# A change to a kernel

A Trainium2 kernel in raw Bass. Each change is traced through the code before it is run; then its result is given, and at the end why.

## The inputs

From the reference program:

~~~python
D_MODEL = 1024
BATCH = 1
SEQ = 512
DEPTH = 1
GRID_W = 64
CTX_LEN = 256
HG_HEADS = 4
HG_DK = 128
HG_DV = 128
HG_KEY = HG_HEADS * HG_DK
HG_VAL = HG_HEADS * HG_DV
HG_CHUNK = 64
ATT_HEADS = 8
ATT_KV_HEADS = 2
ATT_HEAD_DIM = 64
ATT_GROUPS = ATT_HEADS // ATT_KV_HEADS
ATT_Q = ATT_HEADS * ATT_HEAD_DIM
ATT_KV = ATT_KV_HEADS * ATT_HEAD_DIM
Q_BLOCK = 128
ROPE_AXIS_DIM = ATT_HEAD_DIM // 2
ROPE_THETA = 10000.0
N_EXPERTS = 16
EC_CAPACITY_FACTOR = 2
EXPERT_FF = 1024
IN_SPLITS = (HG_KEY, HG_KEY, HG_KEY, HG_VAL, HG_VAL, ATT_Q, ATT_KV, ATT_KV, D_MODEL, D_MODEL)
IN_COLS = 3 * HG_KEY + 2 * HG_VAL + ATT_Q + 2 * ATT_KV + 2 * D_MODEL
N_MOD = 6
NORM_EPS = 1e-6
HEAD_DIM = 64
N_ATTN_HEADS = 8
N_KV_GROUPS = 2
HEADS_PER_GROUP = N_ATTN_HEADS // N_KV_GROUPS
ATTN_WIDTH = N_ATTN_HEADS * HEAD_DIM
CONV_WIDTH = D_MODEL - ATTN_WIDTH
KV_WIDTH = N_KV_GROUPS * HEAD_DIM
N_BRANCH = 3
CMP_BLOCK = 32
CMP_STRIDE = 16
CMP_HIDDEN = 4 * HEAD_DIM
SEL_BLOCK = 64
WINDOW = 512
def setup_inputs(seed=0):
    out = dict(first_inputs(seed))
    for name, value in second_inputs(seed + 1).items():
        if name != "x":
            out[name + "_2"] = value
    return out
def setup_inputs(seed=0):
    import zlib
    import numpy as np
    out = dict(_drawn_inputs(seed))
    spreads = {}
    factors = {'ctx': 4.917,
     'b_mod': 3.23,
     'hg_norm_g': 3.653,
     'q_norm_g': 8.0,
     'k_norm_g': 8.0,
     'g_mix_norm_2': 3.026,
     'g_q_2': 8.0,
     'g_k_2': 8.0,
     'b_cmp1_2': 8.0,
     'b_cmp2_2': 30.916,
     'g_out_2': 4.507,
     'g_ffn_norm_2': 4.195}
    for name, (base, spread) in spreads.items():
        noise = np.random.default_rng([zlib.crc32(name.encode()), seed]).standard_normal(out[name].shape)
        drawn = base * np.exp(spread * noise) if base else spread * noise
        out[name] = __import__('jax').numpy.asarray(drawn.astype(out[name].dtype))
    for name, factor in factors.items():
        out[name] = (out[name] * factor).astype(out[name].dtype)
    return out
~~~

## The kernel

This version passes the check below. Parts that the changes do not touch are left out, as marked.

~~~python
import itertools
from contextlib import ExitStack
import numpy as np
import concourse.bass as bass
from concourse import mybir
F32 = mybir.dt.float32
F32R = mybir.dt.float32r
U8 = mybir.dt.uint8
U32 = mybir.dt.uint32
ALU = mybir.AluOpType
ACT = mybir.ActivationFunctionType
AX = mybir.AxisListType.X
NS = 8
LEVELS = [64, 32, 16, 8, 4, 2, 1]
EPS = 1e-6
# ... lines 16 to 21 stand in the diff
class Signal:
    def __init__(self, sem):
        self.sem, self.n, self.at, self.known, self.total = sem, 0, {}, False, 0
    def up(self, key=None):
        self.n += 1
        if key is not None:
            assert self.at.get(key, self.n) == self.n, key
            self.at[key] = self.n
        return 1
    def also(self, key):
        self.at[key] = self.n
    def __getitem__(self, key):
        return self.sem, self.at[key] if self.known else 1
    @property
    def last(self):
        return self.sem, self.n
    @property
    def end(self):
        return self.sem, self.total if self.known else 1
class Silent:
    def __getattr__(self, name):
        return self
    def __call__(self, *args, **kwargs):
        return self
class Area:
    def __init__(self, nc, lo, hi):
        self.nc, self.at, self.hi = nc, lo, hi
    def take(self, name, shape, dt=F32):
        words = -(-int(np.prod(shape[1:])) * mybir.dt.size(dt) // 4)
        words = -(-words // 8) * 8
        assert self.at + words <= self.hi, (name, self.at + words - self.hi)
        t = self.nc.alloc_sbuf_tensor_at(name, list(shape), dt, offset=BASE + 4 * self.at)
        self.at += words
        return t.ap()
class Ring:
    FIRST = (0, 6, 2, 0, 4, 3)
# ... lines 58 to 62 left out
        self.slots, self.value, self.before, self.free = [], [], [], {}
# ... lines 64 to 161 left out
def program(nc, d, out):
# ... lines 163 to 220 left out
    xT, sq, rinv = top.take("xT", [128, 8, 512]), top.take("sq", [128, 2, 512]), top.take("rinv", [128, 512])
# ... lines 222 to 252 left out
    rr2 = m9.take("rr2", [128, 32])
# ... lines 254 to 274 left out
    cN, rm, cT, eps = sq[:, 0, :], sq[:, 1, :], ss[:, 0:4], ss[:, 7:8]
    spare = ss[:, 6:7]
# ... lines 277 to 301 left out
    def bank(key):
        b, n = where.get(key, (0, 2))
        return PS[:, 512 * b:512 * (b + n)]
# ... lines 305 to 326 left out
    pe_sel, act_sel, dve_sel = signal("pe_sel"), signal("act_sel"), signal("dve_sel")
# ... lines 328 to 374 left out
    def pe(T):
        every, six = Banks(0, 8), Banks(0, 6)
        def turn(dst, src, k=128):
            return T.transpose(dst, src, ident[0:k, 0:k])
# ... lines 379 to 765 left out
        def router():
# ... lines 767 to 773 left out
            b = pool.take(T, "square", act_moe["rms"])
            T.wait_ge(*dve_moe["sums"])
            for i in range(4):
                mm = T.matmul(b[:, 8 * i:8 * i + 8], rinv[:, 128 * i:128 * i + 128], ones[:, 0:8], start=True, stop=True)
# ... lines 778 to 789 left out
            for n, (src, h) in enumerate(((gv, 0), (ifl, 0), (gr, 1), (ifl, 1))):
                for e2 in range(2):
                    mm = T.matmul(b[64 * e2:64 * e2 + 64, 8 * n:8 * n + 8], src, ident[0:64, 32 * h + e2:32 * h + 16:2],
# ... lines 793 to 888 left out
        def select():
            early, pool, four = Banks(0, 8), Banks(4, 8), Banks(0, 4)
            T.wait_ge(*dve_sec["qn", 1])
            for i in range(4):
                b = early.take(T, ("q2T", i), act_sel["q2T", i])
# ... lines 894 to 896 left out
            for v, src in enumerate((ksw, kww)):
                b = early.take(T, ("k2T", v), act_sel["k2T", v])
                for i in range(4):
                    mm = turn(b[:, 128 * i:128 * i + 128], src[:, i, 0:128])
                mm.then_inc(pe_sel.sem, pe_sel.up(("k2T", v)))
            b = early.take(T, "vc2", act_sel["rinv"])
            for k in range(4):
                T.wait_ge(*act_sel["vc2", k])
                T.matmul(b, ones, sq[:, k % 2, :], start=(k == 0), stop=(k == 3)) \
                    .then_inc(pe_sel.sem, pe_sel.up(("vc2", k)))
            T.wait_ge(*dve_sel["blk"])
            b = early.take(T, "hdk", act_sel["hdk"])
# ... lines 909 to 917 left out
            T.wait_ge(*act_sel["k2T", 1])
            T.wait_ge(*act_sel["dist"])
            T.wait_ge(*pool_sec["slopes"])
            def scores(m):
                i, j, v = sel_steps[m]
                nk = 128 * (i + 1)
                b = four.take(T, ("s2", m), act_sel["e", m], 2)
# ... lines 925 to 932 left out
            def compress1():
                b = pool.take(T, "hdn", act_sel["hdn"])
                T.wait_ge(*act_sel["hdk"])
# ... lines 936 to 938 left out
            def compress2():
                T.wait_ge(*act_sel["hdn"])
                for v in range(2):
                    b = pool.take(T, ("kc", v), dve_sel["kc", v])
# ... lines 943 to 947 left out
            def compress3():
                b = pool.take(T, "kcT", act_sel["kcT"])
                T.wait_ge(*dve_sel["kcn"])
                turn(b[:, 0:32], kcm[:, 0, :], 32).then_inc(pe_sel.sem, pe_sel.up("kcT"))
            def c_scores(i):
                T.wait_ge(*act_sel["kcT"])
                b = pool.take(T, ("cs", i), dve_sel["cs", i], 2)
# ... lines 955 to 960 left out
            def c_turn(i):
                b = pool.take(T, ("cpT", i), dve_sel["cpT", i], 2)
                T.wait_ge(*dve_sel["cp", i])
# ... lines 964 to 966 left out
            def turn2(m):
                i, j, v = sel_steps[m]
                T.wait_ge(*dve_sel["sc", m])
                for g in range(2):
                    b = pool.take(T, ("pT2", m, g), (dve_sel if v * g else act_sel)["pT", m, g])
# ... lines 972 to 974 left out
            def values2(m):
                i = sel_steps[m][0]
                b = pool.take(T, ("o2", i), dve_sel["mx", i])
                T.wait_ge(*dve_sel["cpT", i])
# ... lines 979 to 982 left out
                for v, vt in enumerate((ksw, kww)):
                    T.wait_ge(*act_sel["pT", m - 1 + v, 1 - v])
                    if v:
                        T.wait_ge(*dve_sel["pT", m, 1])
# ... lines 987 to 992 left out
            def square2(i):
                b = pool.take(T, ("tot2", i), dve_sel["tot", i] if i else act_sel["rms2", 0])
                T.wait_ge(*act_sel["sqa", i])
# ... lines 996 to 1002 left out
        def ffn():
# ... lines 1004 to 1006 left out
            for n, (key, *_) in enumerate(ffn_chunks):
                if key[0] == "wo2":
# ... lines 1009 to 1013 left out
                    if t == 7:
                        pool = Banks(0, 8)
                        for i in range(4):
                            for q in range(2):
                                if (i, q) == (1, 0):
                                    total3(total, 1)
                                if (i, q) == (2, 1):
                                    b = pool.take(T, "sum3", act_ffn["rinv"])
# ... lines 1022 to 1128 left out
    def load_rows(E, first, n, done):
        at = [0, 0]
        for i, (t, name, k) in enumerate(((0, "c", 8), (0, "c_ctx", 8), (0, "norm1_g", 8), (0, "norm2_g", 8),
# ... lines 1132 to 1135 left out
            src = d[name].rearrange("(r p) -> r p", p=128)
            if first <= i < first + n and name == "g_out_2":
                E.dma_start(rows[at[t]:at[t] + 4, t, :].rearrange("j (g e) -> j g e", g=2),
                            d[name][0:512].rearrange("(g j e) -> j g e", g=2, e=64)).then_inc(done, 16)
                E.dma_start(rows[at[t] + 4:at[t] + 8, t, :], src[4:8]).then_inc(done, 16)
            elif first <= i < first + n:
                E.dma_start(rows[at[t]:at[t] + k, t, :], src).then_inc(done, 16)
            at[t] += k
    def act(A):
# ... lines 1145 to 1150 left out
        def inverse_root(to, src, scale, s, key, bias=None):
            A.activation(to, src, ACT.Ln, bias=eps if bias is None else bias, scale=scale).then_inc(s.sem, s.up())
            A.wait_ge(*s.last)
            A.activation(to, to, ACT.Exp, scale=-0.5).then_inc(s.sem, s.up(key))
        def setup():
# ... lines 1156 to 1164 left out
            def root(a, z):
                A.wait_ge(*dve_in["ms", a])
                A.activation(ss[:, a:z], ss[:, a:z], ACT.Sqrt).then_inc(s.sem, s.up(("rms", a)))
            def tokens(k):
                A.wait_ge(*pe_in["hx", k])
                A.activation(hT[:, k, 256:768], bank(("hx", k)), ACT.Identity, bias=modc[:, k, 0:1],
# ... lines 1171 to 1180 left out
            root(2, 6)
# ... lines 1182 to 1187 left out
            root(0, 2)
            A.wait_ge(*dve_in["lb"])
            A.activation(lbt[:, 1:3, :], lbt[:, 1:3, :], ACT.Exp).then_inc(s.sem, s.up("lb"))
# ... lines 1191 to 1195 left out
            for k in range(8):
                A.wait_ge(*pe_in["hc", k | 1])
                b = bank(("hc", k & 6))[:, 256 * (k % 2):256 * (k % 2) + 256]
                for to, key in ((hT[:, k, 0:256], "hc"), (hSc[:, k, :], "hic")):
                    A.activation(to, b, ACT.Identity, bias=modc[:, k, 1:2], scale=A1[:, 1, k:k + 1]) \
                        .then_inc(s.sem, s.up((key, k)))
        def qkv():
            s = act_in
            def root(name, n):
                A.wait_ge(*dve_in["ms", name])
                A.activation(rr[:, 0:n], rr[:, 0:n], ACT.Sqrt).then_inc(s.sem, s.up(("rms", name)))
# ... lines 1207 to 1211 left out
            root("q", 32)
# ... lines 1213 to 1218 left out
            root("k", 12)
# ... lines 1220 to 1227 left out
        def attention():
            s = act_att
            def scores(u):
# ... lines 1231 to 1234 left out
                for g in range(2):
                    c = A.activation(pb[n % 2][:, g, 384 * kh:384 * kh + 384], bank(("s", u))[:, 512 * g:512 * g + 384], ACT.Exp,
                                     bias=st[:, n % 2, 0, kh, g:g + 1], accum_out=st[:, n % 2, 1, kh, g:g + 1])
                c.then_inc(s.sem, s.up(("e", u)))
            def scale(n):
                A.wait_ge(*dve_att["gap", n])
                A.activation(st[:, n % 2, 3], st[:, n % 2, 3], ACT.Exp).then_inc(s.sem, s.up(("gap", n)))
# ... lines 1242 to 1265 left out
        def prepare(q):
# ... lines 1267 to 1303 left out
            A.activation(LF, LF, ACT.Ln).then_inc(s.sem, s.up(("ln", q)))
# ... lines 1305 to 1315 left out
            if r == 0:
                A.wait_ge(*dve_scan["l6", q])
                A.activation(LF, LF, ACT.Exp).then_inc(s.sem, s.up(("lf", q)))
            else:
                A.wait_ge(*dve_scan["gg", q])
                A.activation(LF, GG, ACT.Exp).then_inc(s.sem, s.up(("lf", q)))
# ... lines 1322 to 1325 left out
            if r == 0:
                A.activation(qe, GG[:, :, 256:768], ACT.Exp).then_inc(s.sem, s.up(("x1", q)))
            else:
                A.wait_ge(*dve_scan["x1", q])
                A.activation(qe, qe, ACT.Exp).then_inc(s.sem, s.up(("x1", q)))
            A.activation(dec, dec, ACT.Exp).then_inc(s.sem, s.up(("dec", q)))
# ... lines 1332 to 1334 left out
        def combine(q):
            s = act_scan
            hp, r = divmod(q, 2)
            def level(l):
                if l < 7:
                    A.wait_ge(*pool_scan["x", q, l])
                    A.activation(Xs[l % 2], Xs[l % 2], ACT.Exp).then_inc(s.sem, s.up(("x", q, l)))
# ... lines 1342 to 1362 left out
        def mix():
# ... lines 1364 to 1405 left out
                        A.dma_start(xk, d["x"].rearrange("(t p) n -> p t n", p=128)).then_inc(s_x2, 16)
                else:
                    t = key[1]
                    A.wait_ge(*dve_mix["y", t])
                    if t >= 4:
                        A.wait_ge(*pe_mix["sums", 0])
                    A.activation(sqs[t % 4], xT[:, t, :], ACT.Square).then_inc(s.sem, s.up(("sqy", t)))
                    if t == 1:
                        A.wait_ge(s_fold, 16)
                        A.dma_start(fine, foldd.rearrange("x (p k) -> p x k", k=8)).then_inc(s_fold, 16)
            for h in range(2, 4):
                A.activation(sq1[:, h - 2, :], oT[:, h, :], ACT.Square).then_inc(s.sem, s.up(("sq", h)))
            copy_hi(wRg, mix_chunks, 5)
            gate(0)
            gate(1)
            gated(0)
            gate(2)
            gated(1)
            gate(3)
            copy_hi(wRg, mix_chunks, 6)
            for h in range(2, 4):
                A.wait_ge(*pe_mix["hn", h])
                inverse_root(sq1[:, h - 2, :], bank(("hn", h))[:, 0:512], 1.0 / 128, s, ("hn", h))
            copy_hi(wRg, mix_chunks, 7)
            branch_gate(0, 0)
            branch_gate(0, 1)
            gated(2)
            copy_hi(wR1, mix_chunks, 8)
            branch_gate(0, 2)
            gated(3)
            copy_hi(wR1, mix_chunks, 9)
            branch_gate(0, 3)
            for n in range(10, len(mix_chunks) + 1):
                if n < len(mix_chunks):
                    copy_hi(wR1, mix_chunks, n)
# ... lines 1441 to 1447 stand in the diff
            inverse_root(rinvc, bank("square")[:, 0:32].rearrange("p (i x) -> p i x", x=8)[:, :, 0], 1.0 / (32 * 1024), s, "rms")
            A.wait_ge(*dve_moe["lg"])
            A.activation(lgt, lgt, ACT.Exp).then_inc(s.sem, s.up("lg"))
            for i in range(4):
                for q in range(2):
                    A.wait_ge(*pe_moe["h2k", i, q])
                    A.activation(by_eight(h2k[:, i, :], q), bank(("h2k", i, q)).rearrange("t (p k) -> t k p", k=8), ACT.Copy,
                                 scale=rinvc[:, i:i + 1]).then_inc(s.sem, s.up(("h2k", i, q)))
                A.wait_ge(*s.last)
                A.dma_start(h2d[128 * i:128 * i + 128, :], h2k[:, i, :]).then_inc(s_h2, 16)
            A.dma_start(iot, d["k_iota"].rearrange("(a b) -> a b", a=2).partition_broadcast(128)).then_inc(s_iot, 16)
            A.wait_ge(*dve_moe["gv"])
            A.copy(gr, gv[:, ::-1]).then_inc(s.sem, s.up("gr"))
            A.wait_ge(s_fold, 32)
        def experts():
            s = act_moe
            def expert_in(p):
                for q in range(2):
                    A.wait_ge(*pe_moe["xe", p, q])
                    for k in range(4 * q, 4 * q + 4):
                        c = A.activation(xeT[:, k, p % 2, :], bank(("xe", p, q))[:, 128 * (k % 4):128 * (k % 4) + 128],
                                         ACT.Identity, bias=fine[:, 1, k:k + 1], scale=fine[:, 0, k:k + 1])
                        if k % 2:
                            c.then_inc(s.sem, s.up(("xeT", p, k // 2)))
                    s.also(("xe", p, q))
            expert_in(0)
            for p in range(8):
                A.wait_ge(*pe_moe["gate", p, 3])
                if p:
                    A.wait_ge(*pe_moe["hT", p - 1, 1])
                A.activation(hid, bank(("moe", "gate", p)).rearrange("t (p k) -> t k p", k=8), ACT.Sigmoid) \
                    .then_inc(s.sem, s.up(("sig", p)))
                if p < 7:
                    expert_in(p + 1)
                for hf in range(2):
# ... lines 1483 to 1494 left out
                A.activation(squares2[k % 6], xT[:, k, :], ACT.Square).then_inc(s.sem, s.up(("sq", k)))
                if k == 3:
                    A.wait_ge(*pe_moe["down", 7, 3])
                    copy_hi(wR2, sec_chunks, 0)
        def second():
            s = act_sec
            def after(key):
                name = {0: ("k", 0), 1: ("k", 1), 2: ("q", 0), 3: ("q", 1)}.get(key[1]) if key[0] == "conv" else None
                if name:
                    m = {"k": 8, "q": 16}[name[0]]
                    A.wait_ge(*dve_sec["ms", name])
                    A.activation(rr2[:, 0:m], rr2[:, 0:m], ACT.Sqrt).then_inc(s.sem, s.up(("rms", name)))
                if key[0] in ("kv", "q", "kw") and key[1] == 6:
                    if key[0] == "q":
                        A.wait_ge(*dve_sec["raw", 1])
                        for v in range(2):
                            for g in range(2):
                                src = kcv[64 * g:64 * g + 64, v, :]
                                A.dma_start(shA[0:64, 2 * v + g, :], src).then_inc(s_sh, 16)
                                A.dma_start(shA[64:128, 2 * v + g, 0:511], src[:, 1:512]).then_inc(s_sh, 16)
                        A.dma_start(wc2, d["w_cmp2_2"].rearrange("v (k p) n -> p v k n", p=128)).then_inc(s_k2, 16)
                        A.dma_start(dist, d["k_dist"]).then_inc(s_k2, 16)
                        A.dma_start(cb, d["k_cb"]).then_inc(s_k2, 16)
                        A.dma_start(cmk, d["k_cm"]).then_inc(s_k2, 16)
                    if key[0] == "kv":
                        A.wait_ge(*dve_sec["cT"])
                    for i in range(4):
                        b, sc = bank((key[0], "tile", i)), cT[:, i:i + 1]
                        A.wait_ge(*pe_mm[key, i])
                        if key[0] == "kv":
                            c = A.activation(ksw[:, i, :], b[:, 0:256], ACT.Copy, scale=sc)
                        elif key[0] == "q":
                            c = A.activation(q2[:, i, :].rearrange("p (j g e) -> p g j e", g=2, e=64),
                                             b[:, 0:512].rearrange("p (g j e) -> p g j e", g=2, e=64), ACT.Copy, scale=sc)
                        else:
# ... lines 1530 to 1535 stand in the diff
                    copy_hi(wR2, sec_chunks, n)
                if n == 2:
                    A.wait_ge(*dve_sec["rm"])
                    A.activation(rinv, bank(("sum2", 0))[:, 0:512], ACT.Ln, bias=eps, scale=1.0 / (32 * 1024)) \
                        .then_inc(s.sem, s.up("lnr"))
                    A.wait_ge(*dve_sec["total"])
                    A.activation(cN, cN, ACT.Ln).then_inc(s.sem, s.up())
                    A.wait_ge(*s.last)
                    A.activation(cN, cN, ACT.Exp, scale=-0.5).then_inc(s.sem, s.up("cN"))
                    A.activation(rinv, rinv, ACT.Exp, scale=-0.5).then_inc(s.sem, s.up("rinv"))
# ... lines 1546 to 1551 stand in the diff
                A.wait_ge(*pe_sel["q2T", i])
                A.copy(q2T[:, :, 128 * i:128 * i + 128], bank(("q2T", i)).rearrange("p (j q) -> p j q", j=4)) \
                    .then_inc(s.sem, s.up(("q2T", i)))
            for v in range(2):
                A.wait_ge(*pe_sel["k2T", v])
                A.copy(kT2[:, v, :], bank(("k2T", v))).then_inc(s.sem, s.up(("k2T", v)))
            for k in range(4):
                if k >= 2:
                    A.wait_ge(*pe_sel["vc2", k - 2])
                A.activation(sq[:, k % 2, :], vc[:, k, :], ACT.Square).then_inc(s.sem, s.up(("vc2", k)))
            A.wait_ge(s_k2, 64)
            A.copy(distR, dist).then_inc(s.sem, s.up("dist"))
            A.wait_ge(*pe_sel["vc2", 3])
            inverse_root(rinv, bank("vc2")[:, 0:512], 1.0 / 512, s, "rinv")
            A.wait_ge(*pe_sel["hdk"])
            A.copy(hdk, bank("hdk")[:, 0:256]).then_inc(s.sem, s.up("hdk"))
            def scores(m):
                nk = 128 * (sel_steps[m][0] + 1)
                if m >= 4:
                    A.wait_ge(*pe_sel["pT", m - 4, 1])
                A.wait_ge(*dve_sel["max", m])
                for g in range(2):
                    c = A.activation(p2[m % 4][:, g, 0:nk], bank(("s2", m))[:, 512 * g:512 * g + nk], ACT.Exp,
                                     bias=st2[:, m % 4, 0, g:g + 1], accum_out=st2[:, m % 4, 1, g:g + 1])
                c.then_inc(s.sem, s.up(("e", m)))
            def compress1():
                A.wait_ge(*pe_sel["hdn"])
                for hh in range(2):
                    for v in range(2):
                        o = 128 * hh + 64 * v
# ... lines 1582 to 1590 stand in the diff
            def c_exp(i):
                A.wait_ge(*dve_sel["cd", i])
                A.activation(cp[:, :, 0:31], cp[:, :, 0:31], ACT.Exp).then_inc(s.sem, s.up(("ce", i)))
            def turn2(m):
                i, j, v = sel_steps[m]
                if i < 3 and j + v == 0:
                    A.wait_ge(*pe_sel["o", i + 1])
                for g in range(2 - v):
                    A.wait_ge(*pe_sel["pT", m, g])
                    A.copy(pT2[v][:, 0:i + 1, g, j, :],
                           bank(("pT2", m, g))[:, 0:128 * i + 128].rearrange("p (c q) -> p c q", q=128)) \
                        .then_inc(s.sem, s.up(("pT", m, g)))
            def values2(m):
                i = sel_steps[m][0]
                A.wait_ge(*pe_sel["o", i])
                if i < 2:
                    A.wait_ge(*pe_sel["tot", i + 2])
                A.activation(sq[:, i % 2, :], bank(("o2", i)), ACT.Square).then_inc(s.sem, s.up(("sqa", i)))
# ... lines 1609 to 1616 stand in the diff
                    A.wait_ge(*dve_sel["conv"])
                    conv_hi((4, 5))
                    A.wait_ge(*pe_sel["pT", 29, 1])
                    copy_hi(wR3, ffn_chunks, 0)
                else:
                    conv_hi((6, 7))
                    A.wait_ge(*dve_sel["tot", 1])
                    A.activation(rinv[:, 128:512], rinv[:, 128:512], ACT.Ln).then_inc(s.sem, s.up())
                    A.wait_ge(*s.last)
                    A.activation(rinv[:, 128:512], rinv[:, 128:512], ACT.Exp, scale=-0.5).then_inc(s.sem, s.up("rinv1"))
            def conv_hi(ks):
                for k in ks:
                    A.copy(hR3[:, 0, k - 4], mixT[:, k, :]).then_inc(act_ffn.sem, act_ffn.up(("mR", k)))
            select_order(scores, compress1, compress2, compress3, lambda i: None, c_exp, lambda i: None, lambda i: None,
                         lambda i: None, drain, turn2, values2, square2)
        def ffn():
            s = act_ffn
            for n in range(len(ffn_chunks) + 1):
                if 0 < n < len(ffn_chunks):
                    copy_hi(wR3, ffn_chunks, n)
                if n == 0:
                    A.wait_ge(*dve_sel["n2"])
                    for k in range(4):
                        A.copy(hR3[:, 0, k + 4], mixT[:, k, :]).then_inc(s.sem, s.up(("mR", k)))
                    continue
                key = ffn_chunks[n - 1][0]
                if key[0] == "wo2":
                    t = key[1]
                    A.wait_ge(*dve_ffn["x4", t])
                    if t >= 4:
                        A.wait_ge(*pe_ffn["sums", 0])
                    A.activation(squares3[t % 4], xT[:, t, :], ACT.Square).then_inc(s.sem, s.up(("sq", t)))
                    A.activation(xR3[:, 0, t], xT[:, t, :], ACT.Copy, scale=colA[:, 56 + t:57 + t]) \
                        .then_inc(s.sem, s.up(("h4", t)))
                    if t == 7:
                        A.wait_ge(*dve_ffn["mR", 7])
                        for i in range(4):
                            for q in range(2):
                                if (i, q) == (2, 0):
                                    A.wait_ge(*pe_ffn["sum3"])
                                    inverse_root(rinv, bank("sum3")[:, 0:512], 1.0 / (32 * 1024), s, "rinv")
# ... lines 1658 to 1669 left out
        def head_norms():
            for h in range(2):
                yield
                A.wait_ge(*pe_scan["hn", h])
                A.activation(dg, bank(("hn", h))[:, 0:512], ACT.Ln, bias=eps, scale=1.0 / 128) \
                    .then_inc(act_scan.sem, act_scan.up(("lnh", h)))
                A.wait_ge(*act_scan.last)
                A.activation(dg, dg, ACT.Exp, scale=-0.5).then_inc(act_scan.sem, act_scan.up(("hn", h)))
# ... lines 1678 to 1735 left out
    def dve(V):
# ... lines 1737 to 1761 left out
        def setup():
            s = dve_in
            V.memset(ones, 1.0).then_inc(s.sem, s.up("ones"))
            V.memset(ss, EPS).then_inc(s.sem, s.up("eps"))
# ... lines 1766 to 1782 left out
            def norm(a, z):
                V.wait_ge(*act_in["ss", z - 1])
                V.tensor_scalar(ss[:, a:z], ss[:, a:z], 1.0 / 1024, EPS, ALU.mult, ALU.add).then_inc(s.sem, s.up(("ms", a)))
            def scale(a, z):
                V.wait_ge(*act_in["rms", a])
                V.reciprocal(ss[:, a:z], ss[:, a:z]).then_inc(s.sem, s.up())
# ... lines 1789 to 1803 left out
            def low(k):
                V.wait_ge(*dve_in["hx", k - k % 2])
                V.wait_ge(*act_in["hi", k])
                V.tensor_tensor(hS(1, k, 256, 768), hT[:, k, 256:768], hS(0, k, 256, 768).bitcast(F32), ALU.subtract) \
                    .then_inc(s.sem, s.up(("lx", k)))
            norm(2, 6)
            scale(2, 6)
            mod_rows(0)
            mod_cols(0)
            mod_rows(2)
            sub_lo(wS, first_chunks, 0)
            mod_cols(2)
            gains(0)
            tokens(0)
            low(0)
            low(1)
            tokens(2)
            mod_rows(1)
            low(2)
            low(3)
            sub_lo(wS, first_chunks, 1)
            norm(0, 2)
            scale(0, 2)
            mod_cols(1)
            mod_rows(3)
            sub_lo(wS, first_chunks, 2)
            mod_cols(3)
            gains(1)
            tokens(4)
            low(4)
            low(5)
            tokens(6)
            low(6)
            low(7)
            sub_lo(wS, first_chunks, 3)
            for k in range(8):
# ... lines 1840 to 1846 stand in the diff
            V.wait_ge(*s.last)
            V.tensor_reduce(r[0:P, 0:n], t[0:P, 0:64 * n].rearrange("p (n e) -> p n e", e=64), AX, ALU.add) \
                .then_inc(s.sem, s.up())
# ... lines 1850 to 1860 stand in the diff
            g4 = gain.unsqueeze(1).unsqueeze(1).broadcast_to([P, nt, nh, 64])
            V.tensor_tensor(src, src, g4, ALU.mult).then_inc(s.sem, s.up())
        def rotate(src, nt, nh):
            s = dve_in
            s4 = src.rearrange("p t h (a u f) -> p t (h a) u f", a=2, u=2)
            sw = tA[:, 0:64 * nt * nh].rearrange("p (t h u f) -> p t h u f", t=nt, u=2, f=16)
            V.wait_ge(*s.last)
            V.tensor_copy(sw[:, :, :, 0, :], s4[:, :, :, 1, :]).then_inc(s.sem, s.up())
            V.tensor_copy(sw[:, :, :, 1, :], s4[:, :, :, 0, :]).then_inc(s.sem, s.up())
            V.wait_ge(*s.last)
            a4 = tA[:, 0:64 * nt * nh].rearrange("p (t h e) -> p t h e", h=nh, e=64)
            V.tensor_tensor(a4, a4, rope[:, :, 1, :].unsqueeze(2).broadcast_to([128, nt, nh, 64]), ALU.mult) \
                .then_inc(s.sem, s.up())
            V.tensor_tensor(src, src, rope[:, :, 0, :].unsqueeze(2).broadcast_to([128, nt, nh, 64]), ALU.mult) \
                .then_inc(s.sem, s.up())
            V.wait_ge(*s.last)
            return a4
        def keys_and_queries():
            s = dve_in
            sub_lo(wS, first_chunks, 4)
            V.wait_ge(s_masks, 16)
            V.tensor_copy(masks, mstage).then_inc(s.sem, s.up("masks"))
            V.wait_ge(*act_in["lb"])
            V.tensor_tensor(lbt[:, 3, :], lbt[:, 1, :], lbt[:, 2, :], ALU.add).then_inc(s.sem, s.up())
            V.wait_ge(*s.last)
            V.reciprocal(lbt[:, 3, :], lbt[:, 3, :]).then_inc(s.sem, s.up())
            V.wait_ge(*s.last)
            V.tensor_tensor(lb, lbt[:, 1, :], lbt[:, 3, :], ALU.mult).then_inc(s.sem, s.up())
            V.tensor_tensor(omlb, lbt[:, 2, :], lbt[:, 3, :], ALU.mult).then_inc(s.sem, s.up())
            V.memset(reset, 1).then_inc(s.sem, s.up())
            V.wait_ge(*s.last)
            V.memset(reset[:, 0:768:128], 0).then_inc(s.sem, s.up())
            V.wait_ge(s_gb, 16 * 8)
            V.wait_ge(s_rope, 16)
            k4 = akv[:, :, :].rearrange("p t (h e) -> p t h e", e=64)
            V.wait_ge(*act_in["aq", 3])
            sub_lo(wS, first_chunks, 5)
            head_norm(s, q4, 4, 8, gb[:, 0, :], 0.125, tA, rr, ("ms", "q"), act_in["rms", "q"])
# ... lines 1899 to 1902 left out
            head_norm(s, k4, 6, 2, gb[:, 1, :], 1.0, tA, rr, ("ms", "k"), act_in["rms", "k"])
# ... lines 1904 to 1917 left out
        def attention():
# ... lines 1919 to 1924 left out
            def scale(n):
# ... lines 1926 to 1936 left out
                V.reciprocal(low[:, 1, :], low[:, 1, :]).then_inc(s.sem, s.up())
# ... lines 1938 to 2186 left out
        def router():
# ... lines 2188 to 2193 left out
            V.tensor_copy(rinv, bank("total1")[:, 0:512]).then_inc(s.sem, s.up("sums"))
# ... lines 2195 to 2198 left out
            V.wait_ge(*act_moe["rms"])
# ... lines 2200 to 2210 left out
            V.reciprocal(lst[:, 2, :], lst[:, 1, :]).then_inc(s.sem, s.up())
# ... lines 2212 to 2279 left out
        def second():
            s = dve_sec
            def norm(name, src, nt, nh, gain, scale):
                head_norm(s, src.rearrange("p t (h e) -> p t h e", e=64), nt, nh, gain, scale, tA1, rr2, ("ms", name),
                          act_sec["rms", name])
# ... lines 2285 to 2333 left out
            for n in range(1, len(sec_chunks) + 1):
                if n < len(sec_chunks):
                    sub_lo(wR2, sec_chunks, n)
                if n == 2:
# ... lines 2338 to 2343 left out
                    V.wait_ge(*act_sec["rinv"])
# ... lines 2345 to 2347 left out
                if 5 <= n < 13:
                    k = n - 5
                    V.wait_ge(*dve_moe["h3", k])
                    V.scalar_tensor_tensor(xT[:, k, :], xT[:, k, :], colA[:, 32 + k:33 + k], rinv, ALU.mult, ALU.mult) \
                        .then_inc(s.sem, s.up())
        def select():
            s = dve_sel
# ... lines 2355 to 2357 left out
            for v in range(2):
                for g in range(2):
                    source = shA[:, 2 * v + g, :].rearrange("p (i l) -> p i l", l=16)
                    for half in range(2):
                        src = source[:, half:half + 31, :].rearrange("p i (l u) -> p l u i", u=2)[:, :, 0, :]
                        pe_ = colB[:, 32 + 16 * v + 8 * half:40 + 16 * v + 8 * half]
                        V.tensor_tensor(blkT[:, 8 * half:8 * half + 8, v, g, 0:31], src,
                                        pe_.unsqueeze(2).broadcast_to([128, 8, 31]), ALU.add).then_inc(s.sem, s.up())
            V.memset(blkT[:, :, :, :, 31:32], 0.0).then_inc(s.sem, s.up("blk"))
            V.wait_ge(s_k2, 64)
            def scores(m):
                nk = 128 * (sel_steps[m][0] + 1)
                V.wait_ge(*pe_sel["s", m])
                V.tensor_reduce(st2[:, m % 4, 0, :], bank(("s2", m)).rearrange("p (g x) -> p g x", g=2)[:, :, 0:nk], AX,
                                ALU.max, negate=True).then_inc(s.sem, s.up(("max", m)))
                if m:
                    scale(m - 1)
            def scale(m):
                i, j, v = sel_steps[m]
                nk = 128 * (i + 1)
                r = st2[:, m % 4, 2, :]
                V.wait_ge(*act_sel["e", m])
                V.reciprocal(r, st2[:, m % 4, 1, :]).then_inc(s.sem, s.up())
                V.wait_ge(*s.last)
                V.tensor_tensor(r, r, gat[:, i, :].rearrange("p (g j b) -> p g j b", g=2, b=3)[:, :, j, 1 + v], ALU.mult) \
                    .then_inc(s.sem, s.up())
                V.wait_ge(*s.last)
                for g in range(2):
                    p = p2[m % 4][:, g, 0:nk]
                    V.tensor_scalar(p, p, r[:, g:g + 1], None, ALU.mult).then_inc(s.sem, s.up())
                s.also(("sc", m))
            def compress2():
                for v in range(2):
                    V.wait_ge(*pe_sel["kc", v])
                    V.tensor_tensor(kcm[:, v, :].rearrange("p (g e) -> p g e", g=2),
                                    bank(("kc", v))[0:32, 0:128].rearrange("p (g e) -> p g e", g=2),
                                    gb[0:32, 6 + v, :].unsqueeze(1).broadcast_to([32, 2, 64]), ALU.add) \
# ... lines 2395 to 2401 stand in the diff
                for c in range(4):
                    V.scalar_tensor_tensor(mixT[:, 4 + c, :], vc[:, c, :], colA[:, 52 + c:53 + c], rinv, ALU.mult,
                                           ALU.mult).then_inc(s.sem, s.up())
                s.also("conv")
            def c_scores(i):
                V.wait_ge(*pe_sel["cs", i])
                if i < 3:
                    V.wait_ge(*pe_sel["cpT", i + 1])
                V.tensor_tensor(cp.rearrange("p (g j) s -> p g j s", g=2),
                                bank(("cs", i)).rearrange("p (g j s) -> p g j s", g=2, s=32)[:, :, 0:4, :],
                                cb[:, i].rearrange("p (g j) s -> p g j s", g=2), ALU.add).then_inc(s.sem, s.up(("cs", i)))
                V.wait_ge(*s.last)
                V.tensor_reduce(cst[:, 0, :], cp[:, :, 0:31], AX, ALU.max).then_inc(s.sem, s.up())
                V.wait_ge(*s.last)
                V.tensor_tensor(cp, cp, cst[:, 0, :].unsqueeze(2).broadcast_to([128, 8, 32]), ALU.subtract) \
                    .then_inc(s.sem, s.up(("cd", i)))
            def c_norm(i):
                V.wait_ge(*act_sel["ce", i])
                V.tensor_tensor(cp, cp, cmk[:, i, :].unsqueeze(1).broadcast_to([128, 8, 32]), ALU.mult) \
                    .then_inc(s.sem, s.up())
                V.wait_ge(*s.last)
                V.tensor_reduce(cst[:, 1, :], cp[:, :, 0:31], AX, ALU.add).then_inc(s.sem, s.up())
                V.wait_ge(*s.last)
                V.tensor_scalar(cst[:, 1, :], cst[:, 1, :], 1e-30, None, ALU.max).then_inc(s.sem, s.up())
                V.wait_ge(*s.last)
                V.reciprocal(cst[:, 1, :], cst[:, 1, :]).then_inc(s.sem, s.up())
                V.wait_ge(*s.last)
                V.tensor_tensor(cst[:, 2, :], cst[:, 1, :], gat[:, i, 0:24:3], ALU.mult).then_inc(s.sem, s.up())
                V.wait_ge(*s.last)
                V.tensor_tensor(cp, cp, cst[:, 2, :].unsqueeze(2).broadcast_to([128, 8, 32]), ALU.mult) \
                    .then_inc(s.sem, s.up(("cp", i)))
            def c_put(i):
                V.wait_ge(*pe_sel["cpT", i])
                if i < 3:
                    V.wait_ge(*pe_sel["o", i + 1])
                V.tensor_copy(cpT, bank(("cpT", i))[0:32, :].rearrange("p (h q) -> p h q", h=8)) \
                    .then_inc(s.sem, s.up(("cpT", i)))
            def turn2(m):
                i, j, v = sel_steps[m]
                if m == 30:
                    scale(31)
                if v:
                    if i < 3 and j == 0:
                        V.wait_ge(*pe_sel["o", i + 1])
                    V.wait_ge(*pe_sel["pT", m, 1])
                    V.tensor_copy(pT2[1][:, 0:i + 1, 1, j, :],
                                  bank(("pT2", m, 1))[:, 0:128 * i + 128].rearrange("p (c q) -> p c q", q=128)) \
                        .then_inc(s.sem, s.up(("pT", m, 1)))
            def values2(m):
                i = sel_steps[m][0]
                if i == 0:
                    V.wait_ge(*act_sel["rinv1"])
                    V.tensor_tensor(mixT[:, 0:4, 128:512], mixT[:, 0:4, 128:512],
                                    rinv[:, 128:512].unsqueeze(1).broadcast_to([128, 4, 384]), ALU.mult).then_inc(s.sem, s.up())
                V.wait_ge(*act_sel["sqa", i])
                V.tensor_tensor(mixT[:, 0:4, 128 * i:128 * i + 128],
                                bank(("o2", i))[:, 0:512].rearrange("p (k q) -> p k q", k=4),
                                colA[:, 48:52].unsqueeze(2).broadcast_to([128, 4, 128]), ALU.mult) \
                    .then_inc(s.sem, s.up(("mx", i)))
            def square2(i):
                if i:
                    V.wait_ge(*pe_sel["tot", i])
                    V.tensor_scalar(rinv[:, 128 * i:128 * i + 128], bank(("tot2", i))[:, 0:128], 1.0 / 512, EPS, ALU.mult,
# ... lines 2465 to 2472 stand in the diff
            def drain(m):
                if m == 33:
                    sub_lo(wR3, ffn_chunks, 0)
                for k in (4, 5) if m == 32 else (6, 7):
                    V.wait_ge(*act_ffn["mR", k])
                    V.tensor_tensor(hR3[:, 1, k - 4], mixT[:, k, :], hR3[:, 0, k - 4].bitcast(F32), ALU.subtract) \
                        .then_inc(dve_ffn.sem, dve_ffn.up(("mR", k)))
            mix_conv()
            select_order(scores, lambda: None, compress2, lambda: None, c_scores, lambda i: None, c_norm, lambda i: None,
                         c_put, drain, turn2, values2, square2)
        def ffn():
            s = dve_ffn
            for n in range(len(ffn_chunks) + 1):
                if 0 < n < len(ffn_chunks):
                    sub_lo(wR3, ffn_chunks, n)
                if n == 0:
                    for k in range(4):
                        V.wait_ge(*act_ffn["mR", k])
                        V.tensor_tensor(hR3[:, 1, k + 4], mixT[:, k, :], hR3[:, 0, k + 4].bitcast(F32), ALU.subtract) \
                            .then_inc(s.sem, s.up(("mR", k)))
                    continue
                key = ffn_chunks[n - 1][0]
                if key[0] == "wo2":
                    t = key[1]
                    V.wait_ge(*pe_mm[key, 0])
                    V.tensor_tensor(xT[:, t, :], xT[:, t, :], bank(key)[:, 0:512], ALU.add).then_inc(s.sem, s.up(("x4", t)))
                    V.wait_ge(*act_ffn["h4", t])
                    V.scalar_tensor_tensor(xR3[:, 1, t], xT[:, t, :], colA[:, 56 + t:57 + t], xR3[:, 0, t].bitcast(F32),
                                           ALU.mult, ALU.subtract).then_inc(s.sem, s.up(("h4", t)))
                    if t == 7:
                        V.wait_ge(*pe_ffn["sums", 1])
                        V.tensor_copy(tmp[:, 2, :], bank("total3")[:, 0:512]).then_inc(s.sem, s.up("share"))
                        V.wait_ge(*act_ffn["rinv"])
                elif key[0] == "up":
                    r, j = key[1:]
# ... lines 2508 to 2511 left out
                    V.scalar_tensor_tensor(m, bank(key)[:, 0:512], 0.0, rinv, ALU.max, ALU.mult) \
# ... lines 2513 to 2649 left out
    def sync(S):
        S.dma_start(ident, d["k_ident"]).then_inc(s_ident, 16)
        S.dma_start(xt[:, 2:6, :], d["x"].rearrange("(t p) n -> p t n", p=128)).then_inc(s_x, 16)
        for i in W.order():
# ... lines 2654 to 2660 left out
            for ps, ks, src in sources:
                S.dma_start(W.view(name)[ps, ks, :], src).then_inc(W.ready(name)[0], 16)
# ... lines 2663 to 2733 left out
~~~

## The check

Each version is built for the chip and then run in the instruction-level simulator with its race detector on. The run must end, and the outputs must be finite and agree with the reference within bounds. A version can fail by a data race, a semaphore race, a deadlock, NaN or inf, wrong values, a read of memory that it has not written, or a refusal by the build. The simulator fills memory that was never written with NaN and refuses most reads of bytes that still belong to an earlier tile. The race detector takes semaphore waits and drains, with what follows from them, as order. Queue order serves between TensorE's matmuls and transposes, except in the row-tile case below; on another engine it does not order a compute instruction's write after an earlier compute instruction's read, whatever the distance. It also counts as data races, when nothing orders them, two engines on one PSUM bank and 32-partition quadrant, reads included; two matmuls from different row tiles of one tiling mode into one bank and quadrant; and two Pool instructions in which different Q7 cores both read or both write the same 16 partitions, the cores being counted from each operand's start partition. A wait on an engine's compute instruction covers its earlier compute instructions. Most reads of SBUF or PSUM bytes last written under another tensor's name are refused, padding included.

## Change 1, to the kernel above

~~~diff
--- before.py
+++ after.py
@@ -16,6 +16,7 @@
 BASE = 16512
 TERMS = ((0, 0), (0, 1), (1, 0))
 FILL = ((1,), (1, 1, 2), (1, 2))
+ROOTS = "natural_log_exp_and_others"
 MOD_ORDER = (0, 2, 1, 3)
 MODS = ((6, (5, 6)), (12, (7,)), (6, (8, 9, 10)), (0, (11,)))
 GATE_K = (0, 1, 2, 6, 7, 3, 4, 5)
@@ -1441,7 +1442,7 @@
                 after(mix_chunks[n - 1][0])
         def router():
             s = act_moe
-            A.activation(spare, eps, ACT.Ln).then_inc(s.sem, s.up())
+            A.preload_act_table_set(ROOTS)
             for g in (pe_mix.end, pe_mm[("wo", 7), 0], dve_mix.end, dve_lo[("wo", 7)], act_mix.end):
                 A.wait_ge(*g)
             A.wait_ge(*pe_moe["square"])
@@ -1530,6 +1531,7 @@
                             A.activation(kww[:, i, :], b[:, 0:256], ACT.Copy, scale=sc).then_inc(s.sem, s.up())
                             c = A.activation(gat[:, i, :], b[:, 256:280], ACT.Sigmoid, scale=sc)
                         c.then_inc(s.sem, s.up((key[0], i)))
+            A.preload_act_table_set(ROOTS)
             A.wait_ge(*pe_moe["sums", 1])
             for n in range(1, len(sec_chunks) + 1):
                 if n < len(sec_chunks):
@@ -1546,6 +1548,7 @@
                 after(sec_chunks[n - 1][0])
         def select():
             s = act_sel
+            A.preload_act_table_set(ROOTS)
             for g in (pe_mm[("conv", 11), 0], act_sec.end, dve_sec.end, dve_lo[("conv", 11)]):
                 A.wait_ge(*g)
             for i in range(4):
@@ -1582,9 +1585,12 @@
                         c = A.activation(hdn[:, hh, 64 * v:64 * v + 64], bank("hdn")[:, o:o + 64], ACT.Gelu_apprx_tanh,
                                          bias=colB[:, 28 + 2 * v + hh:29 + 2 * v + hh])
                 c.then_inc(s.sem, s.up("hdn"))
+                A.preload_act_table_set(ROOTS)
             def compress2():
                 A.wait_ge(*dve_sel["ms"])
-                A.activation(rr2[0:32, 0:2], rr2[0:32, 0:2], ACT.Sqrt).then_inc(s.sem, s.up("rms"))
+                A.activation(rr2[0:32, 0:2], rr2[0:32, 0:2], ACT.Ln).then_inc(s.sem, s.up())
+                A.wait_ge(*s.last)
+                A.activation(rr2[0:32, 0:2], rr2[0:32, 0:2], ACT.Exp, scale=-0.5).then_inc(s.sem, s.up("rms"))
             def compress3():
                 A.wait_ge(*pe_sel["kcT"])
                 A.copy(kcT, bank("kcT")[:, 0:32]).then_inc(s.sem, s.up("kcT"))
@@ -1609,8 +1615,7 @@
             def square2(i):
                 if i == 0:
                     A.wait_ge(*pe_sel["tot", 0])
-                    A.activation(rinv[:, 0:128], bank(("tot2", 0))[:, 0:128], ACT.Sqrt, bias=eps, scale=1.0 / 512) \
-                        .then_inc(s.sem, s.up(("rms2", 0)))
+                    inverse_root(rinv[:, 0:128], bank(("tot2", 0))[:, 0:128], 1.0 / 512, s, ("rms2", 0))
             def drain(m):
                 if m == 32:
                     A.wait_ge(*pe_sel["s", 31])
@@ -1840,7 +1845,7 @@
                 V.wait_ge(*act_in["hic", k])
                 V.tensor_tensor(hS(1, k, 0, 256), hT[:, k, 0:256], hS(0, k, 0, 256).bitcast(F32), ALU.subtract) \
                     .then_inc(s.sem, s.up(("lc", k)))
-        def head_norm(s, src, nt, nh, gain, scale, t, r, name, act, P=128):
+        def head_norm(s, src, nt, nh, gain, scale, t, r, name, act, P=128, root=True):
             n = nt * nh
             V.tensor_tensor(t[0:P, 0:64 * n].rearrange("p (t h e) -> p t h e", h=nh, e=64), src, src, ALU.mult) \
                 .then_inc(s.sem, s.up())
@@ -1850,11 +1855,12 @@
             V.wait_ge(*s.last)
             V.tensor_scalar(r[0:P, 0:n], r[0:P, 0:n], 1.0 / 64, EPS, ALU.mult, ALU.add).then_inc(s.sem, s.up(name))
             V.wait_ge(*act)
-            V.reciprocal(r[0:P, 0:n], r[0:P, 0:n]).then_inc(s.sem, s.up())
+            if root:
+                V.reciprocal(r[0:P, 0:n], r[0:P, 0:n]).then_inc(s.sem, s.up())
+                V.wait_ge(*s.last)
             if scale != 1.0:
+                V.tensor_scalar(r[0:P, 0:n], r[0:P, 0:n], scale, None, ALU.mult).then_inc(s.sem, s.up())
                 V.wait_ge(*s.last)
-                V.tensor_scalar(r[0:P, 0:n], r[0:P, 0:n], scale, None, ALU.mult).then_inc(s.sem, s.up())
-            V.wait_ge(*s.last)
             r4 = r[0:P, 0:n].rearrange("p (t h) -> p t h", h=nh).unsqueeze(3).broadcast_to([P, nt, nh, 64])
             V.tensor_tensor(src, src, r4, ALU.mult).then_inc(s.sem, s.up())
             V.wait_ge(*s.last)
@@ -2395,7 +2401,7 @@
                         .then_inc(s.sem, s.up(("kc", v)))
                 V.wait_ge(*s.last)
                 head_norm(s, kcm[:, 0, :].rearrange("p (t h e) -> p t h e", t=1, e=64), 1, 2, gb[0:32, 3, :], 1.0, tA2,
-                          rr2, "ms", act_sel["rms"], 32)
+                          rr2, "ms", act_sel["rms"], 32, root=False)
                 s.also("kcn")
             def mix_conv():
                 V.wait_ge(*act_sel["rinv"])
@@ -2465,8 +2471,7 @@
                                     ALU.add).then_inc(s.sem, s.up(("tot", i)))
                 else:
                     V.wait_ge(*act_sel["rms2", 0])
-                    V.reciprocal(rinv[:, 0:128], rinv[:, 0:128]).then_inc(s.sem, s.up())
-                    V.wait_ge(*s.last)
+                    V.wait_ge(*dve_sel["mx", 0])
                     V.tensor_tensor(mixT[:, 0:4, 0:128], mixT[:, 0:4, 0:128],
                                     rinv[:, 0:128].unsqueeze(1).broadcast_to([128, 4, 128]), ALU.mult) \
                         .then_inc(s.sem, s.up("n2"))
~~~

### Trace

1. The diff, hunk by hunk.
 - `ROOTS` is a new string naming a table set.
 - ACT `router`: the dummy `Ln` of `eps` into `spare` (`ss[:, 6:7]`), with one `act_moe` increment, becomes a table preload.
 - ACT `second`: a preload before `A.wait_ge(*pe_moe["sums", 1])`.
 - ACT `select`: a preload at the top.
 - ACT `compress1`: a preload after the Gelu activations. `compress2`: `Sqrt` on `rr2[0:32, 0:2]` becomes `Ln`, wait, `Exp(-0.5)`, with two `act_sel` increments.
 - ACT `square2(0)`: `Sqrt` from bank `("tot2", 0)` into `rinv[:, 0:128]` becomes `inverse_root`.
 - DVE `head_norm`: a `root` flag guards the reciprocal, and the waits move.
 - DVE `compress2`: passes `root=False`.
 - DVE `square2(0)`: the reciprocal and its wait go, and a wait on `dve_sel["mx", 0]` comes.

2. Router. Does anything lose a value or an order by dropping the dummy? Its output is `spare`; no printed line reads that name, though left-out lines cannot be checked. Its `s.up()` had no key, and `Signal` assigns numbers as the code runs, so every later `act_moe` key drops by one both where it is incremented and where it is looked up. The column `eps` is `ss[:, 7:8]`, written by `V.memset(ss, EPS)` in setup. ACT reads it in `head_norms` and in the `hn` roots of `mix`, all ahead of the router, so the dummy was not what ordered the memset against later uses. Nothing is lost.

3. Preloads. Could one break a following activation? A preload has no tensor operand and no increment, so it touches no bank, slot or semaphore. The Trainium skill's ScalarE page says that a function absent from the active set gives wrong results silently, but also that the compiler back end puts a load before each activation needing one. The set named holds both `Ln` and `Exp`, and copy-like functions appear in every set as filler. After the preload in `second`, `after` still calls `Sqrt` and `Sigmoid`; after the one in `select`, Gelu follows. Each belongs to another set and relies on those inserted loads, exactly where set switches already had to occur. The name is that of a shipped set. In the counting pass a `Silent` engine would accept any method. How the builder treats the call itself is not in the printed lines.

4. `compress2` on ACT. The first new instruction waits as the old one did: `A.wait_ge(*dve_sel["ms"])`, which DVE raises on the `tensor_scalar` that writes `rr2[0:32, 0:2]` as sum/64 + EPS. So `Ln` sees a positive number written in full. `A.wait_ge(*s.last)` stands between `Ln` and `Exp`; with n increments before, `Ln` makes n+1, the wait is for n+1, and `Exp` makes n+2 = key `"rms"`. The in-place read-after-write is ordered. The result is exp(-0.5 ln(ms)) = 1/sqrt(ms). `Ln` without a bias has the same form as `A.activation(cN, cN, ACT.Ln)`. Shapes stay [32, 2] at partition 0, float32 SBUF.

5. `head_norm` with `root=True`. Query case, scale 0.125: reciprocal, wait, `tensor_scalar` by 0.125, wait, then the multiply by `r4`. The old order was reciprocal, wait, scale, wait; identical. Key case, scale 1.0: reciprocal, one wait, multiply. Old: reciprocal, the final wait, multiply; identical. The same holds for the calls from `second`, which pass no flag.

6. `head_norm` with `root=False`, scale 1.0. DVE goes from `V.wait_ge(*act)` straight to `V.tensor_tensor(src, src, r4, ALU.mult)`. Is a wait missing? `r4` reads `rr2[0:32, 0:2]`, whose last writer is the ACT `Exp` carrying `"rms"`, the very value awaited. `src` is `kcm[:, 0, :]`, written by the v = 0 add, and the caller waits on `s.last` before `head_norm`. The square reads `src` earlier; an overwrite after a read on DVE needs a wait, and `V.wait_ge(*s.last)` before the `tensor_reduce` covers the square. With no reciprocal, the value is used once as an inverse root: not inverted twice and not left as a square root. The gain multiply still follows its own wait, and `s.also("kcn")` points to the last increment, which is that multiply.

7. `square2(0)` on ACT. `inverse_root(rinv[:, 0:128], bank(("tot2", 0))[:, 0:128], 1.0 / 512, s, ("rms2", 0))` runs after `A.wait_ge(*pe_sel["tot", 0])`. `Ln` reads PSUM with `bias=eps`, so it takes ln(sum/512 + 1e-6), matching the old argument. Then the wait, then in-place `Exp`. The old `Sqrt` read the same bank and wrote the same 128 columns, so earlier readers of `rinv` meet no new first write. PE frees the bank by `act_sel["rms2", 0]`, now the `Exp`: later than the last bank read, hence safe. Could that delay close a cycle? `Exp` depends only on `Ln`, with no other engine between. Columns 128:512, used by `drain(33)` and the other `tot` writes, are disjoint.

8. `square2(0)` on DVE. The removed `V.wait_ge(*s.last)` waited for the reciprocal and thereby for everything earlier on DVE, including the multiply that wrote `mixT[:, 0:4, 0:128]`. Is that order replaced? `values2` for i = 0 carries `s.up(("mx", 0))` on exactly that writer, with i = 0 giving columns 0:128, and the new `V.wait_ge(*dve_sel["mx", 0])` waits for it. The preceding multiply on 128:512 is earlier and also covered. `values2` of block 0 must precede this in the order, because `tot` for block 0 needs `sqa` 0 from ACT's `values2`; so the wait does not look forward. `rinv[:, 0:128]` comes from `Exp`, awaited by `"rms2"`, and DVE no longer inverts it. One inversion, in the right place.

9. Consumers. The key `"n2"` stays on the final multiply; the count before it drops by one with the reciprocal, and keyed lookups follow. `act_sel` gains two increments, read through keys or ends. No allocation changes, so no space sum is needed.

10. Weighing. Arithmetic, bank release and the DVE orders all close in the printed lines. The riskiest new access is the DVE multiply reading `mixT[:, 0:4, 0:128]` without the old reciprocal's wait; `V.wait_ge(*dve_sel["mx", 0])` closes it. What remains is the builder's handling of the preload call and unseen readers of `spare`. The forecast is a pass.

Verdict before the run: it passes the check (chance of passing: 88 in 100).

### Result

The version passed the check. It also gave the right result on a Trainium2 chip.

## Why change 1 passed

A near version failed with a data race:

~~~text
RaceCondition: Single-core race (core 0)
READ(mixT_147) without proper synchronization with prior op WRITE(mixT_147) which is DVE instruction #1117, but this READ is only synchronized with DVE instructions through #1112.
Prior Instruction I-12423 : DVE TensorTensor wait:S[act_sel]>=108 out=[dt.float32@mixT_147_set:[[4096, 128], [512, 4], [1, 128]]] in=[dt.float32@PS_set+3072:[[4096, 128], [1, 512]], dt.float32@colA_53_set+48:[[128, 128], [1, 4], [0, 128]]] op=AluOpType.mult  update:S[dve_sel]++1
[cut]
~~~

From that version to this one:

~~~diff
--- before.py
+++ after.py
@@ -2472,4 +2472,5 @@
                 else:
                     V.wait_ge(*act_sel["rms2", 0])
+                    V.wait_ge(*dve_sel["mx", 0])
                     V.tensor_tensor(mixT[:, 0:4, 0:128], mixT[:, 0:4, 0:128],
                                     rinv[:, 0:128].unsqueeze(1).broadcast_to([128, 4, 128]), ALU.mult) \
~~~

The place most easily broken is DVE's `square2(0)`. It multiplies `mixT[:, 0:4, 0:128]` in place, and `values2` for i = 0 wrote those columns on the same engine. Previously the reciprocal of `rinv[:, 0:128]` stood between: it raised `dve_sel`, and `V.wait_ge(*s.last)` on it covered every earlier DVE instruction, that writer included. Moving the inverse root to ACT removes both lines. The remaining `V.wait_ge(*act_sel["rms2", 0])` orders the `rinv` values but not that writer: its printed chain (ACT, `pe_sel["tot", 0]`, ACT's square) never waits for the mixT write. `V.wait_ge(*dve_sel["mx", 0])` restores the order, since that key sits on the writer.

The near version lacks only this line. Its message reports a read of `mixT_147` ordered with DVE through #1112, while the write is #1117. The write I-12423, a multiply from PSUM and `colA_53_set+48` into the start of mixT, matches the `("mx", 0)` instruction. The reader is not named; it is likely the multiply below the missing line.

The rule is in the check's text: waits and drains count as order, and a wait on an engine's compute instruction covers its earlier compute instructions. The Trainium skill's VectorE page says that the pipeline drain does not make a same-engine read after write safe.

The trace in hindsight. Step 8 decided it: it saw that the removed wait had ordered mixT as well as `rinv`, and that `dve_sel["mx", 0]` sits on the right writer. The near version's message confirms that this order is needed.

Step 9 is false in "the count before it drops by one with the reciprocal": the count drops by two, because `root=False` skips the unkeyed reciprocal increment in `head_norm` too. Its two added `act_sel` increments recount correctly.

Step 8's claim that the wait does not look forward rested partly on the left-out `select_order`, and step 3 left the builder's treatment of the preload open. The simulator pass settles the first and that the build accepts the preloads. The right result on the chip settles that the table switches were sound there.

To carry over. When a change removes a same-engine instruction off TensorE and the wait on its semaphore, list every earlier read and write that this wait also covered, and find another wait or an explicit drain that orders each later overwrite after them, and each later read after the writes.
